# A change to a kernel

A Trainium2 kernel in raw Bass. Each change is traced through the code before it is run; then its result is given, and at the end why.

## The inputs

From the reference program:

~~~python
D_MODEL = 1024
BATCH = 1
SEQ = 512
DEPTH = 1
HEAD_DIM = 64
RWKV_HEADS = 8
RWKV_DIM = RWKV_HEADS * HEAD_DIM
LORA_W = 64
LORA_A = 64
LORA_G = 128
RWKV_COLS = 3 * RWKV_DIM + LORA_W + LORA_A + LORA_G
ATTN_PATTERNS = ((128, 1), (512, 4), (2048, 16))
ATTN_HEADS_PER_GROUP = 4
ATTN_HEADS = ATTN_HEADS_PER_GROUP * len(ATTN_PATTERNS)
ATTN_DIM = ATTN_HEADS * HEAD_DIM
ATTN_COLS = 3 * ATTN_DIM
ATTN_OUT_DIM = ATTN_HEADS_PER_GROUP * HEAD_DIM
ROT_DIM = HEAD_DIM // 4
ROPE_THETA = 500000.0
N_BRANCH = 2
IN_COLS = RWKV_COLS + ATTN_COLS + N_BRANCH * D_MODEL
MOE_GROUPS = 4
EXPERTS_PER_GROUP = 8
N_EXPERTS = MOE_GROUPS * EXPERTS_PER_GROUP
TOP_K_INNER = 2
D_EXPERT = D_MODEL // 2
MOE_BLOCK = 128
NORM_EPS = 1e-6
GN_EPS = 64e-5
DEPTH_2 = 2
CHUNK = 64
N_HEADS_A = 8
N_IDX_HEADS = 8
D_IDX = 64
TOPK_MAX = 256
Q_BLOCK = 128
N_HEADS_B = 8
N_PAST_CHUNKS = 8
BAND = (N_PAST_CHUNKS + 1) * CHUNK
REL_LO = -(CHUNK - 1)
REL_HI = 256
N_REL = REL_HI - REL_LO + 1
EPS = 1e-6
def setup_inputs(seed=0):
    out = dict(first_inputs(seed))
    for name, value in second_inputs(seed + 1).items():
        if name != "x":
            out[name + "_2"] = value
    return out
def setup_inputs(seed=0):
    import zlib
    import numpy as np
    out = dict(_drawn_inputs(seed))
    spreads = {}
    factors = {'gn_w': 2.832,
     'q_norm_g': 8.0,
     'k_norm_g': 8.0,
     'b_merge': 4.344,
     'b_router_group': 4.395,
     'b_router_expert': 3.527,
     'g_mix_2': 8.0,
     'b_in_2': 7.071,
     'qn_a_2': 8.0,
     'kn_a_2': 8.0,
     'qn_b_2': 8.0,
     'kn_b_2': 8.0,
     'rel_bias_2': 8.0,
     'g_ffn_2': 6.74}
    for name, (base, spread) in spreads.items():
        noise = np.random.default_rng([zlib.crc32(name.encode()), seed]).standard_normal(out[name].shape)
        drawn = base * np.exp(spread * noise) if base else spread * noise
        out[name] = jnp.asarray(drawn.astype(out[name].dtype))
    for name, factor in factors.items():
        out[name] = (out[name] * factor).astype(out[name].dtype)
    return out
~~~

## The kernel

This version passes the check below. Parts that the changes do not touch are left out, as marked.

~~~python
import itertools
from contextlib import ExitStack
import numpy as np
import concourse.bass as bass
from concourse import mybir
F32 = mybir.dt.float32
I32 = mybir.dt.int32
F32R = mybir.dt.float32r
BF16 = mybir.dt.bfloat16
ALU = mybir.AluOpType
ACT = mybir.ActivationFunctionType
AX = mybir.AxisListType.X
M, AD, SU, MX = ALU.mult, ALU.add, ALU.subtract, ALU.max
# ... lines 14 to 18 left out
DECAY = float(np.exp(np.float64(-0.5)))
# ... lines 20 to 76 left out
    def up(self, name, *label, by=1):
        self.counts[name] = self.counts.get(name, 0) + by
        if label:
            self.also(name, *label)
        return self.handle(name), by
    def landed(self, name, *label):
        return self.up(name, *label, by=16)
# ... lines 84 to 86 left out
    def at(self, *label):
        if not self.known:
            return None, 0
        name, value = self.known[label]
        return self.handle(name), value
    def now(self, name):
        return self.handle(name), self.counts.get(name, 0)
# ... lines 94 to 107 left out
    def wait_ge(self, sem, value):
        if value > 0 and self.seen.get(id(sem), 0) < value:
            self.seen[id(sem)] = value
            self.e.wait_ge(sem, value)
# ... lines 112 to 119 left out
    def tensor_tensor(self, *a, **k):
        return self.e.tensor_tensor(*a, **k)
# ... lines 122 to 141 left out
    def dma_start(self, *a, **k):
        return self.e.dma_start(*a, **k)
# ... lines 144 to 158 left out
NW, NH = 4, 3
BASE = 16512
AT_CON, AT_COLB, AT_SMALL, AT_X, AT_H, AT_RING, AT_HALF, AT_FREE, TOP = (0, 1808, 2096, 2816, 6912, 15104, 19200, 25344,
# ... lines 162 to 164 left out
def program(nc, T, out):
    ctx = ExitStack()
    marks = Marks(nc, ctx)
    up, landed, also, at, now = marks.up, marks.landed, marks.also, marks.at, marks.now
# ... lines 169 to 202 left out
    ring = [sb(f"ring{i}", AT_RING + 1024 * i, 1024) for i in range(NW)]
# ... lines 204 to 233 left out
    LAST_WOVEN = len(tiles) - 1
# ... lines 235 to 238 left out
    merges = {"m1": merge_chunks([(0, T["w_rwkv_out"][0]), (1, T["w_attn_out"][0])], w_out)}
# ... lines 240 to 262 left out
    def places(many, few):
        starts = (0, LAST_WOVEN + 1, FIRST_OF_SECOND)
        has = [(n - max(x for x in starts if x <= n)) % (few if FIRST_WOVEN <= n <= LAST_WOVEN else many)
               for n in range(len(tiles))]
        return has, [max([m for m in range(n) if has[m] == has[n]], default=None) for n in range(len(tiles))]
    (ring_of, ring_before), (half_of, half_before) = places(NW, NW - 1), places(NH, NH - 1)
# ... lines 269 to 281 left out
    U = sb("U", rk.lo, 14, 514)
# ... lines 283 to 291 left out
    sp_ = [rk(f"sp{d}", 64) for d in range(2)]
# ... lines 293 to 319 left out
    qk_rows = nc.dram_tensor("qk_rows", [2, 6, 128, 512], F32).ap()
    gate_rows = nc.dram_tensor("gate_rows", [4, 4, 128, 512], F32).ap()
    qT, kT = sb("qT", AT_HALF + 2048, 6, 512), sb("kT", AT_H + 5120, 6, 512)
# ... lines 323 to 327 left out
    mbuf = {"m1": (glog, sb("m1mF", AT_FREE + 16384 + 8192, 4, 512))}
# ... lines 329 to 397 left out
    class Attention:
# ... lines 399 to 416 left out
        def joint(self, u):
            return 2 * (self.span[u][1] - self.span[u][0]) <= 512
        def alone(self, u):
            return self.jobs[self.units[u][0]]["key"][0] == "b"
        def end(self, u):
            if 0 <= u < self.n and self.last(u) and self.jobs[self.units[u][0]]["end"]:
                return self.jobs[self.units[u][0]]
    UNITS1 = [(kind, hp, b) for kind in ("near", "far") for hp in range(2) for b in range(4)]
    N1, LAG1, NS1, NP1 = 16, 2, 4, 3
    KEYS1, MASK1 = (0, 64, 192, 256), (128, 64, 64, 0)
    S1, PT1 = a1s("a1S", NS1, 2, 256), a1s("a1PT", NP1, 2, 256)
    mx1, nm1, l1, was1 = a1s("a1mx", N1, 2), a1s("a1nm", N1, 2), a1s("a1l", N1, 2), a1s("a1was", 2, 4, 4)
    fA1, fB1 = a1s("a1fA", 2, 4, 2), a1s("a1fB", 2, 4, 2)
    J1, OA1, FB1 = ([a1s(f"a1{n}{hp}", 512) for hp in range(2)] for n in ("J", "OA", "FB"))
    oF1 = a1s("a1oF", 512)
    assert a1s.lo <= AT_FREE + 16384
    SCORE1 = ((0, 1), (2, 3))
    def keys1(kind, b):
        return slice(128 * b, 128 * b + 128) if kind == "near" else slice(b, 512, 4)
    def values1(kind, hp, b, h, n):
        hd = 2 * hp + h
        if kind == "near":
            V, c = (Vrow, b + n if b == 0 else b - 1 + n) if b in (0, 3) else (Vmid, b - 1 + n)
            return V[:, c, hd * 64:hd * 64 + 64]
        return Vres[:, b, n * 256 + hd * 64:n * 256 + hd * 64 + 64]
    def attention1_order():
        turns = [0]
        def turn_bank():
            turns[0] += 1
# ... lines 446 to 458 stand in the diff
            yield "step", t
            if t + 1 < N1:
                yield "score", t + 1
            if t < N1:
                yield "fill", t
                yield "exp", t
            if t in BETWEEN:
                yield BETWEEN[t]
            if 0 <= t - LAG1 < N1:
                yield "turn1", t - LAG1, turn_bank()
            if 0 <= t - LAG1 - 1 < N1:
                yield "out1", t - LAG1 - 1
            for step, *which in special.get(t, []):
                if step in ("joint", "permute", "spread"):
                    banks[step, *which] = turn_bank(),
                yield step, *which, *banks.get((step.removesuffix("_out"), *which), ())
    jobs = []
    for kind in ("b", "a"):
        for hp in range(4):
            for tb in range(4):
                w = (tb + 1) * 128
                qs = slice(tb * 128, tb * 128 + 128)
                if kind == "a":
                    piece_ = (qaT[:, hp, qs], kaT[:, 0, 0:w], (sel[tb], sel[tb]), [[va[:, c, :] for c in range(tb + 1)]] * 2)
                    o = (oaH[hp], oaL[hp])
                else:
                    piece_ = (qbT[:, hp, qs], kbT[:, hp, 0:w],
                              [bias[:, (2 * hp + h) % 4, 512 - w:512] for h in range(2)],
                              [[vb[:, c, (2 * hp + h) * 64:(2 * hp + h) * 64 + 64] for c in range(tb + 1)] for h in range(2)])
                    o = (obH[hp], obL[hp])
                jobs.append(dict(pieces=[piece_], c=tb * 128, out=o, first=tb == 0, end=tb == 3, tb=tb, hp=hp,
                                 key=(kind, hp), acc=hp % 2))
# ... lines 491 to 510 left out
        who, ci, ch = WOVEN[n]
# ... lines 512 to 514 left out
    EARLY = ("cum", "cl", "gain", "key", "kds", "Kt", "ka", "Bb", "Aa")
# ... lines 516 to 523 left out
    def front_order():
        early = lambda *xs: [("early", 0, d, x) for x in xs for d in range(2)]
        after = {(0, 0): [],
# ... lines 527 to 533 left out
                 (2, 2): [("kk", 0, "inverse")] + early("gain", "key") + [("shift", 7)],
                 (2, 3): [("kk", 0, "spread")] + early("kds") + [("U", 2), ("shift", 0)] + early("Kt"),
# ... lines 536 to 544 left out
    def recurrence_order():
# ... lines 546 to 565 left out
        for pr in range(4):
# ... lines 567 to 569 left out
            for i in range(i0, N_PREP):
# ... lines 571 to 574 left out
                if pr < 3 and i < i0 + 5:
                    yield "kk", pr + 1, ("squares", "sums", "root", "inverse", "spread")[i - i0]
# ... lines 577 to 661 left out
    def beside(L):
        steps, by_step = list(gate_steps(L)), {}
        for t in range(33):
            n = 2 - t % 2 if t < 16 else 1 - t % 2
            by_step[t] = [x for _ in range(n) if steps for x in steps.pop(0)]
        assert not steps
        return by_step
    def tensor_program(pe):
# ... lines 670 to 737 left out
        def run(steps):
            for _ in steps:
# ... lines 740 to 753 left out
        def raw_norm(tag, banks, spare, first):
# ... lines 755 to 765 left out
            for t in range(4):
# ... lines 767 to 769 left out
                if t >= 2:
                    i.then_inc(*up("norm_pe", tag, "spread", t - 2))
# ... lines 772 to 806 left out
        def rw_kk(pr, x):
# ... lines 808 to 816 left out
            if x == "spread":
# ... lines 818 to 949 left out
        def attention(A):
            def scores(u):
# ... lines 952 to 955 left out
                for h, b in enumerate(A.score_banks[u % 2]):
                    j = pe.matmul(bank(b)[:, 0:k.shape[-1]], q[HP[h], :], k[HP[h], :], start=True, stop=True)
                    free[b] = [(A.tag, "fill", u, h)]
                j.then_inc(*up("at_pe", A.tag, "s", u))
            def turn_p(u):
                n, (lo, hi) = A.units[u][0], A.span[u]
                for h in range(2):
                    b = TURN_BANKS[u % 2 if A.joint(u) else h]
                    if h == 0 or not A.joint(u):
                        clear(b)
                    pe.wait_ge(*at(A.tag, "e", n, h))
                    for x in range(lo, hi, 128):
                        c = x - lo + (hi - lo) * (h if A.joint(u) else 0)
                        j = pe.transpose(bank(b)[:, c:c + 128], A.S[:, n % A.n_s, h, x:x + 128], ident)
                    j.then_inc(*up("at_pe", A.tag, "t", u, h))
                    free[b] = [(A.tag, "pt", u, 0 if A.joint(u) else h)]
            def out(u):
# ... lines 973 to 978 left out
                for h in range(1 if A.joint(u) else 2):
# ... lines 980 to 984 left out
                                      A.PT[:, u % A.n_p, h, j * 128:(j + 1) * 128], start=i == 0 and j == 0,
                                      stop=A.last(u) and j == nk - 1)
                m.then_inc(*up("at_pe", A.tag, "o", u))
                if A.end(u):
                    free[b] = [(A.tag, "oF", job["key"])]
                    b = TURN_BANKS[1]
                    clear(b)
                    pe.wait_ge(*at(A.tag, "inv", job["key"]))
                    for x in range(4):
                        for h in range(2):
                            m = pe.matmul(bank(b)[HP[h], x * 128:(x + 1) * 128],
                                          A.l[:, (n - 3 + x) % 8, h:h + 1].to_broadcast([128, 64]), ident, start=True,
                                          stop=True)
                    m.then_inc(*up("at_pe", A.tag, "sums", job["key"]))
                    free[b] = [(A.tag, "Lr", job["key"])]
            scores(0)
            for t in range(A.n + A.lag + 5):
                yield t
                if A.per > 1 and t + 1 < A.n:
                    scores(t + 1)
                if 0 <= t - A.lag < A.n:
                    turn_p(t - A.lag)
                if 0 <= t - A.lag - 1 < A.n:
                    out(t - A.lag - 1)
                if A.per == 1 and t + 1 < A.n:
                    scores(t + 1)
        def a1_score(u):
            kind, hp, b = UNITS1[u]
# ... lines 1013 to 1018 stand in the diff
                    i = pe.matmul(bank(x)[:, 0:256], qT[HP[h], hp, 128 * b:128 * b + 128], kT[HP[h], hp, ks_], start=True,
                                  stop=True)
            else:
                for n in range(2):
                    for h, x in enumerate(banks):
                        i = pe.matmul(bank(x)[:, 128 * n:128 * n + 128], qT[HP[h], 2 + 2 * n + hp, 128 * b:128 * b + 128],
                                      kT[HP[h], 2 + 2 * n + hp, 128 * b:128 * b + 128], start=True, stop=True)
            i.then_inc(*up("at_pe", "a1", "s", u))
            for h, x in enumerate(banks):
                free[x] = [("a1", "fill", u, h)]
        def a1_turn1(u, b):
            clear(b)
            pe.wait_ge(*at("a1", "e", u, 1))
            for h in range(2):
                for n in range(2):
                    i = pe.transpose(bank(b)[:, 256 * h + 128 * n:256 * h + 128 * n + 128],
                                     S1[:, u % NS1, h, 128 * n:128 * n + 128], ident)
            i.then_inc(*up("at_pe", "a1", "t", u))
            free[b] = [("a1", "pt", u)]
        def a1_out(u):
            kind, hp, b = UNITS1[u]
            x = OUT_BANKS[hp]
            if b == 0:
                clear(x)
            if u == 0:
                pe.wait_ge(*at("v_in"))
            pe.wait_ge(*at("a1", "pt", u))
            for n in range(2):
                for h in range(2):
                    i = pe.matmul(bank(x)[HP[h], keys1(kind, b)], values1(kind, hp, b, h, n),
                                  PT1[:, u % NP1, h, 128 * n:128 * n + 128], start=n == 0, stop=n == 1)
            i.then_inc(*up("at_pe", "a1", "o", u))
            if b == 3:
                free[x] = [("a1", "OA", hp)] if kind == "near" else [("a1", "added", hp)]
        def a1_joint(hp, b):
            clear(b)
            pe.wait_ge(*at("a1", "e", 4 * hp + 3, 1))
            for x in range(4):
                for h in range(2):
                    for n, src in enumerate((mx1, l1)):
                        i = pe.matmul(bank(b)[64 * h + 32 * n:64 * h + 32 * n + 32, x * 128:x * 128 + 128],
                                      src[:, 4 * hp + x, h:h + 1].to_broadcast([128, 32]), ident, start=True, stop=True)
            i.then_inc(*up("at_pe", "a1", "joint", hp))
            free[b] = [("a1", "J", hp)]
        def a1_permute(hp, b):
# ... lines 1064 to 1067 left out
            i.then_inc(*up("at_pe", "a1", "permute", hp))
            free[b] = [("a1", "was", hp)]
        def a1_spread(hp, what, b):
            clear(b)
            pe.wait_ge(*at("a1", "factors", hp))
            for r in range(4):
                for h in range(2):
                    i = pe.matmul(bank(b)[HP[h], r:512:4], {"FA": fA1, "FB": fB1}[what][:, hp, r, h:h + 1].to_broadcast([128, 64]),
                                  ident, start=True, stop=True)
            i.then_inc(*up("at_pe", "a1", "spread", what, hp))
# ... lines 1078 to 1301 left out
        handlers = {"rkv": rkv_tile, "kk": rw_kk, "lora": rw_lora, "values": rw_values, "prep": rw_prep, "bonus": rw_bonus,
                    "loop": rw_loop, "gated": rw_gated, "turned": rw_turned, "gemm": rw_gemm,
                    "turn": a1_turn, "mods": lambda: modulation(0)}
        for step, *args in recurrence_order():
            if step in handlers:
                handlers[step](*args)
        for who in ("q", "k"):
            pe.wait_ge(*at("qk_in", who))
        handlers |= {"score": a1_score, "turn1": a1_turn1, "out1": a1_out, "joint": a1_joint, "permute": a1_permute,
                     "spread": a1_spread}
        for step, *args in attention1_order():
            if step in handlers:
                handlers[step](*args)
        merge("m1", lambda k: (yH[k], yL[k]), lambda k: (oH[k], oL[k]), lambda k: ("yL", k),
# ... lines 1316 to 1356 left out
    def scalar_program(ac):
        done = [0]
        def split_to(n, last=LAST_WOVEN):
# ... lines 1360 to 1367 left out
        def ahead(ch, last=LAST_WOVEN):
# ... lines 1369 to 1415 left out
        def raw_norm(tag, xn, ht, shift, spare, first, second, first_tile, last):
# ... lines 1417 to 1428 left out
            for n, ts in enumerate((slice(0, 384), slice(384, 512))):
                ac.wait_ge(*at(tag, "spread", n))
# ... lines 1431 to 1486 left out
        def rw_gemm(n, ti, j):
            if j == 0:
                split_to(WOVEN[n][2].tiles[ti][0] + 1, LAST_WOVEN)
        def rw_spill(n, j):
# ... lines 1491 to 1504 left out
            keep(gate_rows[ci, j] if tag == "g" else v_rows[j * 128:(j + 1) * 128, 512 * ci:512 * ci + ch.w], o, tag, ci, j)
# ... lines 1506 to 1510 left out
        def keep(dst, o, *label):
# ... lines 1512 to 1519 left out
        def a1_turn(who, ci, j):
# ... lines 1521 to 1529 left out
            keep(qk_rows["qk".index(who), 4 * ci + j], staged_at, who, ci, j)
# ... lines 1531 to 1550 left out
        def attention(A):
            for t in range(A.n + A.lag + 5):
                yield t
                if t < A.n and A.last(t):
                    n = A.units[t][0]
                    ac.wait_ge(*at(A.tag, "nm", n))
                    if n >= 8:
                        ac.wait_ge(*at(A.tag, "sums", A.jobs[n // 4 * 4 - 5]["key"]))
# ... lines 1559 to 1563 left out
                if 0 <= u < A.n:
# ... lines 1565 to 1567 left out
                    ac.wait_ge(*at(A.tag, "t", u, int(A.joint(u))))
                    if A.joint(u):
# ... lines 1570 to 1574 left out
                    if not A.joint(u) and A.alone(u):
# ... lines 1576 to 1579 left out
                if job:
                    ac.wait_ge(*at(A.tag, "sums", job["key"]))
                    ac.activation(A.Lr, bank(TURN_BANKS[1]), COPY).then_inc(*up("at_act", A.tag, "Lr", job["key"]))
                job = A.end(u - 3)
                if job:
                    ac.wait_ge(*at(A.tag, "oF", job["key"]))
                    ac.activation(job["out"][0], A.oF, COPY).then_inc(*up("at_act", A.tag, "oH", job["key"]))
        def merge(tag, biases, last):
            plan, wo = merges[tag]
            g, mF = mbuf[tag[0:2]]
            for n, (half, second, br, prod) in enumerate(plan):
                if n == 0:
                    split_to(prod.tiles[0][0] + 2, last)
                ac.wait_ge(*at("glog_in", tag, n))
# ... lines 1594 to 1710 left out
        norm("n1", n1_xn, None, lambda k: col("norm1", k), lambda t: ("x_in", t), 0, LAST_WOVEN)
# ... lines 1712 to 1716 left out
            for cb in range(G_rkv[ci].w // 128):
                j = G_rkv[ci].c0 // 128 + cb
                ac.wait_ge(*at("rkv", ci, cb))
                ac.activation(U[:, j, 1:513], bank(GEMM_BANKS[cb]), COPY).then_inc(*up("ev_act", "U", j))
                also("ev_act", "rkv", ci, "out", cb)
        def x_ready():
            ac.wait_ge(*at("us", 13))
            ac.activation(US[0:64, 12, :], US[0:64, 12, :], ACT.Tanh).then_inc(*up("rw_act"))
            ac.activation(US[:, 13, :], US[:, 13, :], SIG).then_inc(*up("rw_act", "x_ready"))
        def tables():
            rope_tables("t1")
        handlers = {"rkv": rkv_tile, "U": rkv_out, "x": x_ready, "tables": tables, "kk": rw_kk, "lora": rw_lora, "values": rw_values, "early": rw_early, "prep": rw_prep,
                    "turned": rw_turned, "gemm": rw_gemm, "spill": rw_spill, "ms": a1_ms, "turn": a1_turn,
                    "norming": rw_norming}
        for step, *args in recurrence_order():
            if step in handlers:
                handlers[step](*args)
        def a1_exp(u):
            ac.wait_ge(*at("a1", "nm", u))
            for h in range(2):
                ac.activation(S1[:, u % NS1, h, :], S1[:, u % NS1, h, :], EXP, bias=nm1[:, u, h:h + 1],
                              accum_out=l1[:, u, h:h + 1]).then_inc(*up("at_act", "a1", "e", u, h))
        def a1_turn1(u, b):
            if u >= NP1:
                ac.wait_ge(*at("a1", "o", u - NP1))
            ac.wait_ge(*at("a1", "t", u))
            ac.activation(PT1[:, u % NP1, :, :].rearrange("p h x -> p (h x)"), bank(b),
                          COPY).then_inc(*up("at_act", "a1", "pt", u))
# ... lines 1745 to 1751 stand in the diff
            if what == "FB":
                ac.wait_ge(*at("a1", "spread", "FB", hp))
                ac.activation(FB1[hp], bank(b), COPY).then_inc(*up("at_act", "a1", "FB", hp))
        def a1_keep(hp):
            ac.wait_ge(*at("a1", "o", 4 * hp + 3))
            ac.activation(OA1[hp], bank(OUT_BANKS[hp]), COPY).then_inc(*up("at_act", "a1", "OA", hp))
        def a1_finish(hp):
# ... lines 1759 to 1765 stand in the diff
                handlers[step](*args)
            if (step, *args) == ("step", N1 + 2):
                split_to(LAST_WOVEN + 1, FIRST_OF_SECOND - 1)
        merge("m1", lambda n: col("bm", n), FIRST_OF_SECOND - 1)
        norm("n2", xn2, None, lambda k: col("norm2", k), lambda t: ("m1", ("w", 1), "out", t), None, None)
        experts()
        for L in range(2):
            raw_norm(f"n3{L}", n3_xn, n3_ht, lambda k: mod[:, k:k + 1], GEMM_BANKS[2:4],
                     lambda t, L=L: ("f0", "x", 1, 0, t) if L else ("added", 15, 2 * t),
                     lambda t, L=L: ("f0", "x", 1, 1, t) if L else ("added", 15, 2 * t + 1), G_proj[L][0].tiles[0][0], LAST)
            projection(L)
            gates = beside(L)
            for t in attention(A2[L]):
                for step, *x in gates.get(t, []):
                    (gate_tile if step == "gates" else gate_kept)(*x)
            merge(f"m2_{L}", lambda n, L=L: col(f"bg{L}", n), LAST)
            raw_norm(f"n4{L}", n4_xn, n4_ht, lambda k: mod[:, 24 + k:25 + k], SIDE_BANKS[2:4],
                     lambda t, L=L: (f"m2_{L}", "x", 0, t), lambda t, L=L: (f"m2_{L}", "x", 1, t),
                     G_ffn[L][0][0][0][2][0].tiles[0][0], LAST)
            ffn(L)
    def vector_program(ve):
        done, beside_ffn = [0], [None]
        def split_to(n, last=LAST_WOVEN):
            while done[0] <= min(n, last):
                m = done[0]
                ve.wait_ge(*at("hsplit", m))
                ve.tensor_tensor(tile_view(halfL[half_of[m]], m), tile_view(ring[ring_of[m]], m),
                                 tile_view(halfH[half_of[m]], m).bitcast(F32), SU).then_inc(*up("split_dve", "lsplit", m))
# ... lines 1794 to 1796 left out
        def ahead(ch, last=LAST_WOVEN):
            split_to(ch.tiles[-1][0] + 2, last)
        def norm(tag, xn, ht, scale, shift, first_tile, last):
# ... lines 1800 to 1813 left out
            for what, k in (("ht", 0), ("ht", 1), ("L", 0), ("ht", 2), ("L", 1), ("ht", 3), ("L", 2), ("L", 3), ("ht", 4),
# ... lines 1815 to 1821 left out
                if what == "L":
                    ve.wait_ge(*at(tag, "H", k))
                    if shift is None:
                        i = ve.scalar_tensor_tensor(out=hL[:, k, :], in0=bank(SIDE_BANKS[k % 4]), scalar=scale(k),
                                                    in1=hH[:, k, :].bitcast(F32), op0=M, op1=SU)
                    else:
                        i = ve.tensor_tensor(hL[:, k, :], ht[:, k % 2, :], hH[:, k, :].bitcast(F32), SU)
# ... lines 1829 to 1831 left out
        def raw_norm(tag, xn, ht, scale, shift, banks, first_tile, last, between=None):
# ... lines 1833 to 1845 left out
            for what, k in (("ht", 0), ("ht", 1), ("L", 0), ("ht", 2), ("L", 1), ("ht", 3), ("L", 2), ("L", 3), ("ht", 4),
# ... lines 1847 to 1853 left out
                else:
                    ve.wait_ge(*at(tag, "H", k))
                    ve.scalar_tensor_tensor(out=hL[:, k, :], in0=ht[:, k % 2, :], scalar=shift(k),
                                            in1=hH[:, k, :].bitcast(F32), op0=AD, op1=SU).then_inc(*up(D, tag, "L", k))
                if (what, k) == ("L", 7 if tag[:2] == "n3" else 3):
                    split_to(first_tile + 2, last)
        def rope_tables(tag):
# ... lines 1861 to 1868 left out
            for n, o in enumerate((sn, cs)):
# ... lines 1870 to 1872 left out
                ve.tensor_scalar(t_k, t_k, 12582912.0, None, SU).then_inc(*up(D))
# ... lines 1874 to 1919 left out
        def rw_kk(pr, x):
# ... lines 1921 to 1933 left out
            if x == "spread":
                ve.wait_ge(*at("kk_spread", pr))
                ve.tensor_tensor(kk, kk, bank(Y_BANK), M).then_inc(*up(R_, "kk_normed", pr))
        def rw_early(pr, d, x):
# ... lines 1938 to 1946 left out
            elif x == "cl":
                ve.tensor_tensor(s["lw"], s["cum"], s["lw"], SU).then_inc(*up(D, "ev", pr, d, "cl"))
# ... lines 1949 to 1952 left out
            elif x == "key":
# ... lines 1954 to 2041 left out
        def rw_norming(pr, i):
# ... lines 2043 to 2052 left out
            elif i == 2:
                ve.tensor_tensor(Yc, Yc, repeat_cols(mean, 64), SU).then_inc(*up(R_))
# ... lines 2055 to 2076 left out
        def rw_turned(pr):
            ve.wait_ge(*at("yH", pr))
            ve.tensor_tensor(yL[pr], bank(CHAIN_BANKS[1][1]), yH[pr].bitcast(F32), SU).then_inc(*up(R_, "yL", pr))
        def rw_gemm(n, ti, j):
            if j == 0:
                split_to(WOVEN[n][2].tiles[ti][0] + 1, LAST_WOVEN)
# ... lines 2083 to 2092 left out
            ve.tensor_scalar(z_ss[:, :, 0:H], z_ss[:, :, 0:H], 1.0 / 64, EPS, M, AD).then_inc(*up(H_, "a1", who, ci, "ms"))
# ... lines 2094 to 2138 left out
        def rope(tag, who, Z, H, tmp, half=None):
# ... lines 2140 to 2153 left out
            ve.tensor_tensor(t1, a, b, SU).then_inc(*up(H_, *((tag, who, "rope") if half != 0 else ())))
# ... lines 2155 to 2163 left out
        def attention(A):
            D = "at_dve"
            for t in range(A.n + A.lag + 5):
                if t < A.n:
# ... lines 2168 to 2171 left out
                    if job["key"][0] == "b":
# ... lines 2173 to 2179 left out
                    if i:
                        ve.wait_ge(*at(A.tag, "fill", t - 1, 1))
                    for h in range(2):
                        ve.tensor_tensor_reduce(out=A.S[:, s, h, lo:hi], in0=bank(A.score_banks[t % 2][h])[:, 0:hi - lo],
                                                in1=job["pieces"][i][2][h], scale=1.0,
                                                scalar=A.mx[:, s, i - 1, h:h + 1] if i else SENT, op0=AD, op1=MX,
                                                accum_out=A.mx[:, s, i, h:h + 1]).then_inc(*up(D, A.tag, "fill", t, h))
                    if A.last(t):
                        ve.wait_ge(*at(A.tag, "fill", t, 1))
# ... lines 2189 to 2191 left out
                if 0 <= u < A.n:
                    n, w = A.units[u][0], A.span[u][1] - A.span[u][0]
                    if A.end(u):
                        l = A.l[:, n % 8 - 3:n % 8 + 1, :]
                        ve.wait_ge(*at(A.tag, "e", n, 1))
                        ve.reciprocal(l, l).then_inc(*up(D, A.tag, "inv", A.jobs[n]["key"]))
                    if not A.joint(u) and not A.alone(u):
# ... lines 2199 to 2204 left out
                if job:
                    ve.wait_ge(*at(A.tag, "Lr", job["key"]))
                    ve.wait_ge(*now(D))
                    ve.tensor_tensor(A.oF, bank(OUT_BANKS[job["acc"]]), A.Lr, M).then_inc(*up(D, A.tag, "oF", job["key"]))
                job = A.end(u - 3)
                if job:
                    ve.wait_ge(*at(A.tag, "oH", job["key"]))
                    ve.tensor_tensor(job["out"][1], A.oF, job["out"][0].bitcast(F32),
                                     SU).then_inc(*up(D, A.tag, "oL", job["key"]))
# ... lines 2214 to 2217 left out
        def merge(tag, last):
# ... lines 2219 to 2221 left out
            for n, (half, second, br, prod) in enumerate(plan):
# ... lines 2223 to 2234 left out
                for cb in range(4 * second):
                    d = 4 * half + cb
                    ve.wait_ge(*at(tag, "mH", d))
                    ve.tensor_tensor(mL[:, d, :], gn_[:, cb, :], mH[:, d, :].bitcast(F32),
                                     SU).then_inc(*up(D, tag, "mL", d))
            for n, ch in enumerate(wo):
                ahead(ch, last)
                for tb in range(4):
# ... lines 2243 to 2245 left out
                    if tag == "m1":
# ... lines 2247 to 2262 left out
        def route():
            ve.tensor_scalar(ix4, K("iota", 0, 4), -1.0, 4.0, M, AD).then_inc(*up(O_))
            ve.tensor_copy(sums16[:, 0, :], K("before")).then_inc(*up(O_))
# ... lines 2266 to 2296 left out
            ve.tensor_tensor(tmp4, gl, repeat_cols(mxg, 4), SU).then_inc(*up(O_, "pg_in"))
            ve.tensor_tensor(p2, top8[:, :, 1], top8[:, :, 0], SU).then_inc(*up(O_, "p2_in"))
# ... lines 2299 to 2324 left out
        def shares():
# ... lines 2326 to 2335 left out
            ve.tensor_tensor(o2, ohs, o1, SU).then_inc(*up(O_))
# ... lines 2337 to 2353 left out
            for c in range(3):
                ve.wait_ge(*now(O_))
                ve.tensor_copy(share[:, c, :], left.rearrange("p a b -> p (a b)")).then_inc(*up(O_, *(("share",) * (c == 2))))
                if c < 2:
                    ve.wait_ge(*now(O_))
                    ve.tensor_tensor(rest[c].rearrange("p a b -> p (a b)"), left.rearrange("p a b -> p (a b)"),
                                     share[:, c, :], SU).then_inc(*up(O_))
# ... lines 2361 to 2383 left out
        def experts():
# ... lines 2385 to 2387 left out
            for j in range(16):
# ... lines 2389 to 2419 left out
                for n in range(2):
                    ns = slice(n * 512, n * 512 + 512)
                    ve.wait_ge(*at("YH", j, n))
                    ve.scalar_tensor_tensor(out=YL[:, ns], in0=bank(2 + n), scalar=gslot[:, j:j + 1],
                                            in1=YH[:, ns].bitcast(F32), op0=M, op1=SU).then_inc(*up(O_, "YL", j, n))
# ... lines 2425 to 2556 left out
        def ffn(L):
            tag, D = f"f{L}", "ev_dve"
            beside_ffn[0] = None if L else modulation(1)
            for part, (ups, nk, down) in enumerate(G_ffn[L]):
                for n, (c0, w, (gate, upw)) in enumerate(ups):
# ... lines 2562 to 2574 left out
                    for cb in range(nb):
                        ve.wait_ge(*at(tag, "aH", part, d0 + cb))
                        ve.tensor_tensor(aL[:, d0 + cb, :], gs[:, cb, :], aH[:, d0 + cb, :].bitcast(F32),
                                         SU).then_inc(*up(D, tag, "aL", part, d0 + cb))
# ... lines 2579 to 2595 left out
        norm("n1", n1_xn, None, lambda k: col("norm1", k), None, 0, LAST_WOVEN)
# ... lines 2597 to 2599 left out
            split_to(G_rkv[ci].tiles[ti][0] + 2)
        def tables():
            ve.wait_ge(*at("masks"))
            rope_tables("t1")
            for n, g in enumerate([col("gqk", 0)] + [col(f"gab{L}", g) for L in range(2) for g in (0, 2)]):
                ve.tensor_scalar(g8[:, n:n + 1], g, 0.125, None, M).then_inc(*up("hd_dve", *(("g8",) * (n == 4))))
        handlers = {"rkv": rkv_tile, "tables": tables, "shift": shifted, "kk": rw_kk, "early": rw_early, "begin": rw_begin, "prep": rw_prep, "bonus": rw_bonus,
                    "loop": rw_loop, "norming": rw_norming, "gated": rw_gated, "turned": rw_turned, "ada": rw_ada, "mods_out": rw_mods_out,
                    "gemm": rw_gemm, "sum": a1_sum, "ms": a1_ms, "scale": a1_scale, "gain": a1_gain, "rope": a1_rope_}
        for step, *args in recurrence_order():
            if step in handlers:
                handlers[step](*args)
        ve.wait_ge(*at("toe_in"))
        D1 = "at_dve"
        def a1_fill(u):
            kind, hp, b = UNITS1[u]
            if u >= NS1:
                ve.wait_ge(*at("a1", "t", u - NS1))
            if kind == "far":
                ve.wait_ge(*at("a1", "was", hp))
            ve.wait_ge(*at("a1", "s", u))
            for h in range(2):
                ve.tensor_tensor_reduce(out=S1[:, u % NS1, h, :], in0=bank(SCORE1[u % 2][h])[:, 0:256],
                                        in1=toe[:, MASK1[b]:MASK1[b] + 256] if kind == "near" else toe[:, 384:640],
                                        scale=1.0, scalar=SENT if kind == "near" else was1[:, hp, b, 2 * h:2 * h + 1], op0=AD,
                                        op1=MX, accum_out=mx1[:, u, h:h + 1]).then_inc(*up(D1, "a1", "fill", u, h))
            ve.wait_ge(*at("a1", "fill", u, 1))
            ve.tensor_scalar(nm1[:, u, :], mx1[:, u, :], -1.0, None, M).then_inc(*up(D1, "a1", "nm", u))
        def a1_permute_out(hp, b):
# ... lines 2629 to 2639 stand in the diff
            ve.wait_ge(*at("a1", "e", u0 + 3, 1))
            ve.tensor_tensor(B, B, l1[:, u0:u0 + 4, :], AD).then_inc(*up(D1))
            ve.wait_ge(*now(D1))
            ve.reciprocal(B, B).then_inc(*up(D1))
            ve.wait_ge(*now(D1))
            ve.tensor_tensor(A, A, B, M).then_inc(*up(D1, "a1", "factors", hp))
        def a1_spread_out(hp, what, b):
            if what == "FA":
                ve.wait_ge(*at("a1", "spread", "FA", hp))
                ve.wait_ge(*at("a1", "OA", hp))
                ve.tensor_tensor(OA1[hp], OA1[hp], bank(b), M).then_inc(*up(D1, "a1", "FA", hp))
        def a1_finish(hp):
            ve.wait_ge(*at("a1", "o", 8 + 4 * hp + 3))
            ve.wait_ge(*at("a1", "FB", hp))
            ve.tensor_tensor(FB1[hp], FB1[hp], bank(OUT_BANKS[hp]), M).then_inc(*up(D1, "a1", "added", hp))
            ve.wait_ge(*now(D1))
            ve.tensor_tensor(oF1, OA1[hp], FB1[hp], AD).then_inc(*up(D1, "a1", "oF", hp))
# ... lines 2657 to 2663 stand in the diff
                handlers[step](*args)
            if (step, *args) == ("step", N1 + 2):
                split_to(LAST_WOVEN + 1, FIRST_OF_SECOND - 1)
        merge("m1", FIRST_OF_SECOND - 1)
        norm("n2", xn2, None, lambda k: col("norm2", k), None, None, None)
        route()
        experts()
        for L in range(2):
            raw_norm(f"n3{L}", n3_xn, n3_ht, lambda k: scm[:, k:k + 1], lambda k: mod[:, k:k + 1], SIDE_BANKS,
                     G_proj[L][0].tiles[0][0], LAST, (lambda: modulated(1)) if L else None)
            if L == 0:
                for n in range(2):
                    ve.wait_ge(*at("t2", "sin", n))
            projection(L)
            gates = beside(L)
            for t in attention(A2[L]):
                for step, _, c, *x in gates.get(t, []):
                    if step == "gates" and x[1] == 0:
                        split_to(G_gate2[L][c].tiles[x[0]][0] + 2, LAST)
                if t < 16:
                    top(L, t)
                if t == 15:
                    chosen(L)
            merge(f"m2_{L}", LAST)
            raw_norm(f"n4{L}", n4_xn, n4_ht, lambda k: scf[:, k:k + 1], lambda k: mod[:, 24 + k:25 + k], GEMM_BANKS,
                     G_ffn[L][0][0][0][2][0].tiles[0][0], LAST)
            ffn(L)
    def pool_program(po):
# ... lines 2692 to 2702 left out
                po.dma_start(buf[HP[h], :, :], row).then_inc(*landed("lora"))
        also("lora", "lora_in")
        po.dma_start(t_pi, T["pos1"]).then_inc(*landed("pos1", "t1", "pos_in"))
        po.wait_ge(*at("lsplit", FIRST_WOVEN - 1))
        for who, src in (("q", "q_norm_g"), ("k", "k_norm_g")):
            po.dma_start(z_g[who], T[src][:, 0:16].to_broadcast([128, 16])).then_inc(*landed("gqk"))
        also("gqk", "gqk_in")
        def modulation(L, n):
            m_in, _, _, w = MODULATION[L]
            g, k = n // 8, n % 8
            if n >= 2:
                po.wait_ge(*at("m_used", L, n - 2))
            po.dma_start(m_in[n % 2], T["w_ada_2"][L, k * 128:(k + 1) * 128,
                                                   g * w:(g + 1) * w]).then_inc(*landed(f"m_in{n % 2}", "m_in", L, n))
        for n in range(96):
            modulation(0, n)
        po.wait_ge(*at("tile", LAST_WOVEN))
        po.dma_start(toe, T["toe"]).then_inc(*landed("toe", "toe_in"))
        for ci in range(2):
            for j in range(4):
                po.wait_ge(*at("kept", "v", ci, j))
        po.dma_start(Vrow, v_rows[:, 0:256].rearrange("(t p) n -> p t n", p=128)).then_inc(*landed("v_in"))
        po.dma_start(Vmid, v_rows[64:448, 0:256].rearrange("(t p) n -> p t n", p=128)).then_inc(*landed("v_in"))
        po.dma_start(Vres, v_rows[:, 256:768].rearrange("(p r) n -> p r n", r=4)).then_inc(*landed("v_in", "v_in"))
        po.wait_ge(*at("Y_done", 3))
        for n in range(4):
            for j in range(4):
                po.wait_ge(*at("kept", "g", n, j))
# ... lines 2731 to 2736 stand in the diff
        po.dma_start(t_pi, T["pos2"]).then_inc(*landed("pos2", "t2", "pos_in"))
        po.wait_ge(*at("rows"))
        po.wait_ge(*at("logits"))
        for j in range(1, 16):
            po.wait_ge(*at("srow", int(j >= SLOT_PARTS[0][1])))
            if j != 2:
                po.wait_ge(*at("xt", max(j - 2, 0), 1))
            po.indirect_dma_start(out=Gt[j % 2], out_offset=None, in_=rows,
                                  in_offset=bass.IndirectOffsetOnAxis(ap=srow[:, j:j + 1], axis=0), bounds_check=511,
                                  oob_is_err=False).then_inc(*landed(f"gather{j % 2}", "gathered", j))
            if j == FULL_AT + 1:
                po.wait_ge(*at("flag"))
                known = dict(po.seen)
                with po.branch(flag[0:1, 0:1]):
                    po.wait_ge(*at("y", FULL_AT, 1))
                    po.dma_start(f_xn, rows.rearrange("(t p) d -> p t d", p=128)).then_inc(*landed("f_rows", "f_xn"))
                    po.wait_ge(*at("f_x", 255))
                po.seen = known
        def first_bias(L):
            for lo, c0, w in ((0, 512, 128), (128, 1152, 72)):
                po.dma_start(brow_first[:, lo:lo + w],
                             T["b_in_2"][L:L + 1, c0:c0 + w].to_broadcast([128, w])).then_inc(*landed("brow_first"))
            also("brow_first", f"p{L}", "brow", 0)
        first_bias(0)
        for L in range(2):
            tag = f"p{L}"
            po.wait_ge(*at(f"n3{L}", "L", 7))
            for n, name in enumerate(("qn_a_2", "kn_a_2")):
# ... lines 2765 to 2774 left out
            for h in range(8):
                if h >= 4:
                    po.wait_ge(*at(f"a2{L}", "fill", 4 * (h // 2 - 2) + 3, h % 2))
# ... lines 2778 to 2783 left out
            for n in range(4):
# ... lines 2785 to 2787 left out
                po.dma_start(glog2[n], gate_rows2[L, n].rearrange("c p t -> p c t")
                             ).then_inc(*landed(f"glog{n}", "glog_in", f"m2_{L}", n))
# ... lines 2790 to 2797 left out
    def sync_program(sp):
        def load(n):
            w, nk, pieces = tiles[n]
            r = ring_of[n]
            if ring_before[n] is not None:
                sp.wait_ge(*at("lsplit", ring_before[n]))
            for src, o in pieces:
                dst = tile_view(ring[r], n)[:, :, o:o + src.shape[-1]]
                sp.dma_start(dst, src.rearrange("(k p) n -> p k n", p=128)).then_inc(*landed(f"ring{r}"))
            also(f"ring{r}", "tile_in", n)
        def expert_tile(i):
            j, part, h = i // 6, i % 6 // 2, i % 2
            src = T[("w_gate", "w_up", "w_down")[part]][0, 2 * j + h]
            nk = (8, 8, 4)[part]
            dst, src = wslot[i % 8].rearrange("p (k n) -> p k n", k=nk), src.rearrange("(p k) n -> p k n", p=128)
            if i in (8, 9):
                sp.wait_ge(*at("gate_half"))
                sp.dma_start(dst[:, 0:4, :], src[:, 0:4, :]).then_inc(*landed(f"wslot{i % 8}"))
                return
            if i >= 8:
                jb, pb = (i - 8) // 6, (i - 8) % 6 // 2
                sp.wait_ge(*(at("gu", jb, pb) if pb < 2 else at("y", jb, 1)))
            elif i == 7:
                sp.wait_ge(*at("logits"))
            sp.dma_start(dst, src).then_inc(*landed(f"wslot{i % 8}", "expert_in", i))
        def second_halves():
            sp.wait_ge(*at("gu", 0, 0))
            for i in (8, 9):
                dst = wslot[i % 8].rearrange("p (k n) -> p k n", k=8)
                src = T["w_up"][0, i - 6].rearrange("(p k) n -> p k n", p=128)
                sp.dma_start(dst[:, 4:8, :], src[:, 4:8, :]).then_inc(*landed(f"wslot{i % 8}", "expert_in", i))
        for t in (0, 2):
            sp.dma_start(X[:, t, :], T["x"][0, t * 128:(t + 1) * 128, :]).then_inc(*landed(f"x{t}", "x_in", t))
        for n in range(LAST_WOVEN + 1):
            load(n)
        sp.wait_ge(*at("tile", LAST_WOVEN))
        for who, (n, o) in {"q": (0, qT), "k": (1, kT)}.items():
# ... lines 2835 to 2846 stand in the diff
        sp.wait_ge(*at("m1", ("p", 3), 3))
        for i in range(2, 4):
            expert_tile(i)
        sp.wait_ge(*at("tile", FIRST_OF_SECOND - 1))
        for i in range(4, 7):
            expert_tile(i)
        for t in range(4):
            sp.wait_ge(*at("n2", "xn", t))
            sp.dma_start(rows[t * 128:(t + 1) * 128, :], xn2[:, t, :]).then_inc(*landed("rows"))
        also("rows", "rows")
        for i in range(7, 10):
            expert_tile(i)
        second_halves()
        for i in range(10, 6 * FULL_AT + 6):
            expert_tile(i)
        sp.wait_ge(*at("flag"))
        known = dict(sp.seen)
        with sp.branch(flag[0:1, 0:1]):
            sp.wait_ge(*at("y", FULL_AT, 1))
            for x in range(32):
                for n, name in enumerate(("w_gate", "w_up", "w_down")):
                    if x:
                        sp.wait_ge(*(at("f_gu", 4 * x - 1, 1) if n < 2 else at("f_y", 8 * x - 1)))
                    nk = (8, 8, 4)[n]
                    sp.dma_start(wslot[F_SLOTS[n]].rearrange("p (k n) -> p k n", k=nk),
                                 T[name][0, x].rearrange("(k p) n -> p k n",
                                                         p=128)).then_inc(*landed(f"f_w{n}", "f_in", 3 * x + n))
            sp.wait_ge(*at("f_x", 255))
        sp.seen = known
        for i in range(6 * FULL_AT + 6, 96):
            expert_tile(i)
        sp.wait_ge(*at("gu", 15, 1))
        for n in range(FIRST_OF_SECOND, FIRST_OF_SECOND + NW):
            load(n)
        for n in range(FIRST_OF_SECOND + NW, len(tiles)):
            load(n)
        for tb in range(4):
            sp.wait_ge(*at("f1", "x", 1, 1, tb))
            sp.dma_start(out[0, tb * 128:(tb + 1) * 128, :], X[:, tb, :]).then_inc(*landed("out", "out", tb))
        sp.wait_ge(*at("out", 3))
# ... lines 2887 to 2911 left out
def kernel(**inputs):
    import concourse.bacc as _bacc
    from concourse.bass_utils import run_bass_kernel_spmd as _run
    a = {k: np.asarray(x) for k, x in inputs.items()}
# ... lines 2916 to 2945 left out
    arrays = {k: np.ascontiguousarray(x) for k, x in arrays.items()}
    nc = _bacc.Bacc("TRN2", target_bir_lowering=False, num_devices=1)
    T = {k: nc.dram_tensor(f"in_{k}", x.shape, mybir.dt.from_np(x.dtype), kind="ExternalInput").ap()
         for k, x in arrays.items()}
    out = nc.dram_tensor("out_x", (1, 512, 1024), F32, kind="ExternalOutput").ap()
    program(nc, T, out)
    r = _run(nc, [{f"in_{k}": x for k, x in arrays.items()}], core_ids=[0])
    return r.results[0]["out_x"]
~~~

## The check

Each version is built for the chip and then run in the instruction-level simulator with its race detector on. The run must end, and the outputs must be finite and agree with the reference within bounds. A version can fail by a data race, a semaphore race, a deadlock, NaN or inf, wrong values, a read of memory that it has not written, or a refusal by the build. The simulator fills memory that was never written with NaN and refuses most reads of bytes that still belong to an earlier tile.

## Change 1, to the kernel above

~~~diff
--- before.py
+++ after.py
@@ -446,13 +446,13 @@
             return TURN_BANKS[turns[0] % 2]
         special = {}
         for hp in range(2):
-            steps = ((4, "joint"), (5, "joint_out"), (6, "permute"), (7, "permute_out"), (7, "keep"), (12, "factors"),
-                     (14 - hp, "spread", "FB"), (15 - hp, "spread_out", "FB"), (15 - 2 * hp, "spread", "FA"),
-                     (16 - 2 * hp, "spread_out", "FA"), (16 - hp, "finish"))
+            steps = ((4, "joint"), (5, "joint_out"), (6, "permute"), (7, "permute_out"), (7, "keep"), (12 - hp, "less"),
+                     (13 - hp, "factors"), (14 - 2 * hp, "spread", "FB"), (15 - 2 * hp, "spread_out", "FB"),
+                     (15 - 2 * hp, "spread", "FA"), (16 - 2 * hp, "spread_out", "FA"), (16 - hp, "finish"))
             for late, step, *what in steps:
                 special.setdefault(4 * hp + late, []).append((step, hp, *what))
         for steps in special.values():
-            steps.sort(key=lambda x: x[1])
+            steps.sort(key=lambda x: (x[0] not in ("less", "factors"), x[1]))
         banks = {}
         yield "score", 0
         for t in range(20):
@@ -1013,6 +1013,9 @@
             banks = SCORE1[u % 2]
             for x in banks:
                 clear(x)
+            if kind == "far" and (hp, b) == (0, 0):
+                for who in ("q", "k"):
+                    pe.wait_ge(*at("qk_far", who))
             if kind == "near":
                 ks_ = slice(KEYS1[b], KEYS1[b] + 256)
                 for h, x in enumerate(banks):
@@ -1745,7 +1748,7 @@
         def a1_joint_out(hp, b):
             ac.wait_ge(*at("a1", "joint", hp))
             ac.activation(J1[hp], bank(b), COPY).then_inc(*up("at_act", "a1", "J", hp))
-        def a1_factors(hp):
+        def a1_shrink(hp):
             ac.wait_ge(*at("a1", "less", hp))
             ac.activation(fA1[:, hp, :, :], fA1[:, hp, :, :], EXP).then_inc(*up("at_act", "a1", "shrink", hp))
         def a1_spread_out(hp, what, b):
@@ -1759,7 +1762,7 @@
             ac.wait_ge(*at("a1", "oF", hp))
             ac.activation(oH[hp], oF1, COPY).then_inc(*up("at_act", "a1", "oH", ("g", hp)))
         del handlers["turned"]
-        handlers |= {"exp": a1_exp, "turn1": a1_turn1, "joint_out": a1_joint_out, "factors": a1_factors,
+        handlers |= {"exp": a1_exp, "turn1": a1_turn1, "joint_out": a1_joint_out, "less": a1_shrink,
                      "spread_out": a1_spread_out, "keep": a1_keep, "finish": a1_finish, "turned_out": rw_turned}
         for step, *args in attention1_order():
             if step in handlers:
@@ -2629,11 +2632,14 @@
             ve.wait_ge(*at("a1", "permute", hp))
             ve.tensor_copy(was1[:, hp, :, :], bank(b).rearrange("p (r c) -> p r c", r=4)[:, :, 0:128:32]
                            ).then_inc(*up(D1, "a1", "was", hp))
+        def a1_less(hp):
+            u0 = 8 + 4 * hp
+            ve.wait_ge(*now(D1))
+            ve.tensor_tensor(fA1[:, hp, :, :], was1[:, hp, :, 0:4:2], mx1[:, u0:u0 + 4, :],
+                             SU).then_inc(*up(D1, "a1", "less", hp))
         def a1_factors(hp):
             u0 = 8 + 4 * hp
             A, B = fA1[:, hp, :, :], fB1[:, hp, :, :]
-            ve.wait_ge(*now(D1))
-            ve.tensor_tensor(A, was1[:, hp, :, 0:4:2], mx1[:, u0:u0 + 4, :], SU).then_inc(*up(D1, "a1", "less", hp))
             ve.wait_ge(*at("a1", "shrink", hp))
             ve.tensor_tensor(B, A, was1[:, hp, :, 1:4:2], M).then_inc(*up(D1))
             ve.wait_ge(*now(D1))
@@ -2657,7 +2663,7 @@
             ve.wait_ge(*at("a1", "oH", ("g", hp)))
             ve.tensor_tensor(oL[hp], oF1, oH[hp].bitcast(F32), SU).then_inc(*up(D1, "a1", "oL", ("g", hp)))
         del handlers["gated"], handlers["turned"]
-        handlers |= {"fill": a1_fill, "permute_out": a1_permute_out, "factors": a1_factors, "spread_out": a1_spread_out,
+        handlers |= {"fill": a1_fill, "permute_out": a1_permute_out, "less": a1_less, "factors": a1_factors, "spread_out": a1_spread_out,
                      "finish": a1_finish, "gated_out": rw_gated, "turned_out": rw_turned}
         for step, *args in attention1_order():
             if step in handlers:
@@ -2731,6 +2737,7 @@
         for n in range(4):
             po.dma_start(glog[n], gate_rows[n].rearrange("c p t -> p c t")).then_inc(*landed(f"glog{n}", "glog_in", "m1", n))
         po.wait_ge(*at("bon", 3))
+        po.wait_ge(*at("glog_in", "m1", 3))
         po.dma_start(X, T["x"][0].rearrange("(t p) d -> p t d", p=128)).then_inc(*landed("x_again", "x_again"))
         po.dma_start(wr, T["w_router"].rearrange("(k p) n -> p k n", p=128)).then_inc(*landed("router", "router_in"))
         po.wait_ge(*at("tile", FIRST_OF_SECOND - 1))
@@ -2835,12 +2842,15 @@
             for ci in range(2):
                 for j in range(4 - 2 * ci):
                     sp.wait_ge(*at("kept", who, ci, j))
-            sp.dma_start(o, qk_rows[n].rearrange("j p t -> p j t")).then_inc(*landed(f"qk_{who}", "qk_in", who))
+            sp.dma_start(o[:, 0:2, :], qk_rows[n, 0:2].rearrange("j p t -> p j t")).then_inc(*landed(f"qk_{who}", "qk_in", who))
+        for who, (n, o) in {"q": (0, qT), "k": (1, kT)}.items():
+            sp.dma_start(o[:, 2:6, :], qk_rows[n, 2:6].rearrange("j p t -> p j t")
+                         ).then_inc(*landed(f"far_{who}", "qk_far", who))
         for n in range(LAST_WOVEN + 1, FIRST_OF_SECOND):
             if n == LAST_WOVEN + NW:
                 sp.wait_ge(*at("t3", 2))
             load(n)
-            if n == LAST_WOVEN + NW:
+            if n == LAST_WOVEN + 6:
                 sp.wait_ge(*at("a1", "oL", ("g", 1)))
                 for i in range(2):
                     expert_tile(i)
~~~

### Trace

1. Hunks in order.
 - (a) `attention1_order`: "less" becomes its own step, "factors" and the hp=1 spreads move, and the sort key changes. This touches the turn banks.
 - (b) PE waits for `qk_far` before the first far score.
 - (c, d) ACT renames `a1_factors` to `a1_shrink`, registered under "less".
 - (e, f) DVE splits `a1_factors` into `a1_less` and `a1_factors`. Buffers are `fA1`, `fB1`, `was1`, `mx1`.
 - (g) Pool waits for `glog_in` m1 3 before reloading `X`.
 - (h) SP cuts the q and k loads into j 0:2 and j 2:6, with new semaphores `far_q` and `far_k`.
 - (i) SP moves the wait on oL and expert tiles 0 and 1 from after tile LAST_WOVEN+4 to after LAST_WOVEN+6.

2. Schedule by hand.
 - hp=0: less 12, factors 13, spread FB 14, out FB 15, spread FA 15, out FA 16, finish 16.
 - hp=1 (base 4): less 4+11=15, factors 16, spread FB 4+12=16, out FB 17, spread FA 4+13=17, out FA 18, finish 19.
 - The loop runs t=0..19, so nothing falls off.
 - The sort puts less and factors first. At t=15 the order is less(1), out FB(0), FA(0). At t=16 it is factors(1), out FA(0), finish(0), FB(1).
 - The sort is stable, so out FB precedes spread FA. `banks` is filled at spread before each later spread_out looks it up.

3. Does "less" read finished maxima?
 - For hp=0 u0=8, `mx1[:, 8:12]`. The last is fill 11 at t=11, and less runs at t=12 after fill 12.
 - For hp=1 the range is 12:16. Fill 15 runs at t=15, and the loop yields "fill" before the special list.
 - `ve.wait_ge(*now(D1))` covers every earlier `at_dve` increment, including `was` (permute_out at 7 and 11). The Vector page of the Trainium skill warns that the pipeline drain does not protect a same-engine read after write; here the semaphore does. Closed.

4. Does the split lose a wait in `a1_factors`?
 - It opens with `ve.wait_ge(*at("a1", "shrink", hp))`. ACT raises that after its own wait on `less`, so A holds the exponential.
 - `was1` odd columns come from permute_out, already covered by the wait in `a1_less`, earlier on the same queue.
 - B is first written here. The `e` wait, the `now(D1)` waits and the `factors` increment remain.
 - In `B += l1`, the read of the just-written B needs a DVE wait: the unchanged line before it in the hunk context is `ve.wait_ge(*now(D1))`. Kept.

5. Handler registration.
 - ACT has "less": `a1_shrink` and no "factors". DVE has both. PE has neither and skips them.
 - ACT at t=12 runs exp 12, turn1 10, then shrink 0, waiting on DVE's less at t=12. DVE needs shrink only at t=13. No cycle.

6. Can the t=15..17 reordering form a cycle over turn banks? From t=14 each step takes two banks, so turn1 uses one bank (x) and spreads the other (y).
 - PE t=15: turn1 13, out1 12, FA0. Clearing y needs ACT's FB 0. ACT t=15: exp 15, turn1 13, shrink 1, out FB0. Shrink 1 needs DVE less 1, which needs fill 15. Fill 15 needs score 15 (PE t=14), turn 11 (PE t=13) and `was` 1 (t=11). All are earlier.
 - DVE t=16: factors 1 needs shrink 1 and e 15, both ACT t=15. Then out FA0 needs PE's FA0 from t=15 and OA 0 from t=7. Then finish 0 needs o 11 (PE t=14) and FB 0 (ACT t=15).
 - PE t=16: turn1 14 (bank x, freed by pt 13), out1 13, FB1 clearing y after DVE's FA 0, and factors 1. Both DVE steps are independent of it.
 - ACT t=16: turn1 14, then finish 0 waits oF from DVE t=16, and DVE waits oH. This resolves.
 - PE t=17: turn1 15, FA1 clears y after ACT's FB 1 at t=17, which follows ACT turn1 15. PE issues turn1 15 first. No cycle.
 - finish 1 at t=19 needs o 15 (PE t=18) and FB 1.
 `oF1` reuse: DVE finish 0 waits oH and its oL precedes the `now(D1)` of finish 1. The accumulator banks are unaffected.

7. Do scores read q or k before arrival?
 - Near units 0..7 read `qT[HP[h], hp]` and `kT[HP[h], hp, ks_]`, hp 0 or 1, the 0:2 part under `qk_in`.
 - Far units use 2+2n+hp: for hp=0 indices 2 and 4, for hp=1 3 and 5, all within 2:6.
 - The first far unit is u=8, kind "far", (0,0), exactly where the wait stands. Later far units follow on PE. The semaphores reach 16 per DMA, one DMA each.
 - SP issues far loads after all kept waits for both names (4+2=6 blocks each), so the DRAM rows are landed. Shapes are [128,2,512] and [128,4,512] on both sides. SP needs nothing from PE in between, so no deadlock.

8. Could any other reader rely on `qk_in` for the whole buffer? The printed code has only PE waiting on it. The buffers' earlier tenants are guarded by the same SP waits, which precede both pieces.

9. Pool wait: the glog3 DMA is issued just above on the same queue, unconditionally, so 16 arrives. It only delays the reload of `X` and what follows it on Pool. Closed.

10. Is LAST_WOVEN+6 inside the loop?
 - A ring slot is 1024 words. w_rwkv_out is 512x1024 (4096 words per partition, at least 4 tiles), attn out 256x1024 (at least 2), w_out 1024x1024 (at least 8). That is at least 14, so +6 exists and expert tiles 0 and 1 load once, still before 2 and 3.

11. Can loading tiles +5 and +6 before the oL wait break anything?
 - Ring slots count from LAST_WOVEN+1, so +5 takes slot 0 after lsplit +1, and +6 slot 1 after lsplit +2.
 - lsplit +1 comes at step 18. lsplit +2 comes from the merge on ACT and DVE, after a1_finish, and needs only tiles +2 and +3, already loaded. Slot 3 still has its `t3` wait at +4.
 - Neither merge nor the splits need expert tiles 0 and 1. Their wait on oL remains, and a later write keeps every earlier reader ordered.

12. Two new semaphores, `far_q` and `far_k`: the Trainium skill gives 256 per core. The total in use is in lines left out, so no finding rests on it.

13. Weighing. No race, missing wait or cycle was followed to failure. The riskiest new access is the far read of `qT`/`kT` at u=8, closed by `pe.wait_ge(*at("qk_far", who))`. Next is A in `a1_factors`, closed by the `shrink` wait. The forecast is a pass, with residual doubt for left-out lines.

Verdict before the run: it passes the check (chance of passing: 86 in 100).

### Result

The version passed the check. It also gave the right result on a Trainium2 chip.

## Why change 1 passed

A near version failed with a semaphore race:

~~~text
SemaphoreRace: PE (I-6142) waits for semaphore $172 qk_q >= 16, which can be met by SP (I-30942) (incremented it to 16) and also by SP (I-30950) (incremented it to 32): on hardware the wait may pass after either.
~~~

From that version to this one:

~~~diff
--- before.py
+++ after.py
@@ -2846,5 +2846,5 @@
         for who, (n, o) in {"q": (0, qT), "k": (1, kT)}.items():
             sp.dma_start(o[:, 2:6, :], qk_rows[n, 2:6].rearrange("j p t -> p j t")
-                         ).then_inc(*landed(f"qk_{who}", "qk_far", who))
+                         ).then_inc(*landed(f"far_{who}", "qk_far", who))
         for n in range(LAST_WOVEN + 1, FIRST_OF_SECOND):
             if n == LAST_WOVEN + NW:
~~~

The easiest place to break was the split of each q/k load into two DMAs. PE may start near scores once `qk_rows[n, 0:2]` has landed, while the far DMA into `o[:, 2:6, :]` can still be in flight. In the passing version the far half increments its own semaphore, `landed(f"far_{who}", "qk_far", who)`, and PE waits on `qk_far` before far unit 8. Each of the four semaphores has one DMA and one target of 16.

The near version differs only in that name: the far load also counted on `qk_{who}`. Its message reports PE waiting for `qk_q >= 16`, which SP I-30942 (to 16) or I-30950 (to 32) can meet. These are likely the near-half and far-half loads of q; SP issues both with no wait on the first's completion.

The rule is in the message, and the Trainium skill's DMA page agrees: a DMA's 16 counts come from engines that finish independently, so a second in-flight DMA on the same semaphore can fill the count before the first has landed. Stale q or k on a chip from the near version is therefore a supported risk, not run. The passing version ran correctly on the chip.

The trace in hindsight. The forecast was right. Step 7 decided it: near units read indices 0 and 1, far units 2 to 5, `qk_far` stands before unit 8, and "one DMA each" is exactly what the near version lacked. That step did not spell out the shared-count hazard. Recounted, the schedule in steps 2 and 6 (factors at 13 and 16, spreads at 14 to 17) and the far indices hold. Step 1 is loose, since of the hp=1 spreads only FB moves (from 17 to 16), while FA stays at 17. Step 8 on earlier tenants, step 10 on the tile list, step 11 on the merge's splits and step 12 on the semaphore total rested on left-out lines; the pass settles them for this build.

To carry over. When one DMA is split into two in-flight DMAs so that a consumer can start on the first part, check that each part increments its own semaphore and that every reader of the second part waits on the second one.
